# A change to a kernel

A Trainium2 kernel in Tile. Each change is traced through the code before it is run; then its result is given, and at the end why.

## The inputs

From the reference program:

~~~python
D_MODEL = 1024
BATCH = 1
SEQ = 1024
DEPTH = 1
D_FF = 2816
F_GROUPS = 4
F_GROUP_CH = 128
F_WIDTH = F_GROUPS * F_GROUP_CH
DA_HEADS = 4
DA_HEAD_DIM = 64
DA_V_DIM = 2 * DA_HEAD_DIM
QK_WIDTH = DA_HEADS * 2 * DA_HEAD_DIM
V_WIDTH = DA_HEADS * DA_V_DIM
GATE_WIDTH = 2 * D_MODEL
IN_WIDTH = F_WIDTH + 2 * QK_WIDTH + V_WIDTH + GATE_WIDTH
REL_BUCKETS = 32
REL_MAX_DIST = 128
Q_BLOCK = 128
NORM_EPS = 1e-6
SUBLN_EPS = 1e-5
kernel_name = "hybrid_fnet_diffattn_macaron_encoder"
_drawn_inputs = setup_inputs
def setup_inputs(seed: int = 0) -> dict:
    key = jax.random.key(seed)
    ks = jax.random.split(key, 24)
    L, D = DEPTH, D_MODEL
    nrm = lambda k, shape, fan_in: jax.random.normal(k, shape, jnp.float32) * fan_in ** -0.5
    gain = lambda k, shape: 1.0 + 0.02 * jax.random.normal(k, shape, jnp.float32)
    return {
        "x": jax.random.normal(ks[0], (BATCH, SEQ, D), jnp.float32),
        "positions": jnp.broadcast_to(jnp.arange(SEQ, dtype=jnp.int32), (BATCH, SEQ)),
        "rel_bias": 0.1 * jax.random.normal(ks[1], (REL_BUCKETS, DA_HEADS), jnp.float32),
        "ffn1_norm": gain(ks[2], (L, D)),
        "ffn1_wg": nrm(ks[3], (L, D, D_FF), D),
        "ffn1_wu": nrm(ks[4], (L, D, D_FF), D),
        "ffn1_wd": nrm(ks[5], (L, D_FF, D), D_FF),
        "mix_norm": gain(ks[6], (L, D)),
        "w_in": nrm(ks[7], (L, D, IN_WIDTH), D),
        "lambda_q1": 0.1 * jax.random.normal(ks[8], (L, DA_HEAD_DIM), jnp.float32),
        "lambda_k1": 0.1 * jax.random.normal(ks[9], (L, DA_HEAD_DIM), jnp.float32),
        "lambda_q2": 0.1 * jax.random.normal(ks[10], (L, DA_HEAD_DIM), jnp.float32),
        "lambda_k2": 0.1 * jax.random.normal(ks[11], (L, DA_HEAD_DIM), jnp.float32),
        "subln_g": gain(ks[12], (L, DA_V_DIM)),
        "w_fourier_out": nrm(ks[13], (L, F_WIDTH, D), F_WIDTH),
        "w_attn_out": nrm(ks[14], (L, V_WIDTH, D), V_WIDTH),
        "w_out": nrm(ks[15], (L, D, D), D),
        "ffn2_norm": gain(ks[16], (L, D)),
        "ffn2_wg": nrm(ks[17], (L, D, D_FF), D),
        "ffn2_wu": nrm(ks[18], (L, D, D_FF), D),
        "ffn2_wd": nrm(ks[19], (L, D_FF, D), D_FF),
        "final_norm": gain(ks[20], (D,)),
    }
def setup_inputs(seed=0):
    import zlib
    import numpy as np
    out = dict(_drawn_inputs(seed))
    spreads = {}
    factors = {'rel_bias': 3.061,
     'ffn1_norm': 5.818,
     'mix_norm': 3.354,
     'lambda_k1': 8.0,
     'lambda_q2': 8.0,
     'subln_g': 164.471,
     'ffn2_norm': 27.487,
     'final_norm': 25.805}
    for name, (base, spread) in spreads.items():
        noise = np.random.default_rng([zlib.crc32(name.encode()), seed]).standard_normal(out[name].shape)
        drawn = base * np.exp(spread * noise) if base else spread * noise
        out[name] = __import__('jax').numpy.asarray(drawn.astype(out[name].dtype))
    for name, factor in factors.items():
        out[name] = (out[name] * factor).astype(out[name].dtype)
    return out
~~~

## The kernel

This version passes the check below. Parts that the changes do not touch are left out, as marked.

~~~python
from contextlib import ExitStack
import numpy as np
import concourse.bass as bass
import concourse.tile as tile
from concourse import mybir
from concourse.masks import make_identity
from concourse._compat import with_exitstack
F32 = mybir.dt.float32
F32R = mybir.dt.float32r
I32 = mybir.dt.int32
AF = mybir.ActivationFunctionType
ALU = mybir.AluOpType
AX = mybir.AxisListType
PSUM = bass.MemoryType.PSUM
DRAM = bass.MemoryType.DRAM
P = 128
S = 1024
D = 1024
DT = D // P
TT = S // P
HS = S // 2
DFF = 2816
NF = DFF // P
H = 4
NB = 32
PITCH = 2048
EPS = 1e-6
SUB_EPS = 1e-5
LAMBDA_INIT = 0.2
THRESHOLDS = (12, 16, 23, 32, 46, 64, 91)
CHUNKS = (2, 4, 4, 4, 4, 4)
HEAD_ROWS = P * (PITCH + 1) + 64
GEN0 = H * HEAD_ROWS
BIAS_SIZE = GEN0 + H * 4 * P * PITCH
@with_exitstack
def encoder_layer(ctx: ExitStack, tc: tile.TileContext, a: dict, out: bass.AP):
    nc = tc.nc
    pe, act, dve, pool, sp = nc.tensor, nc.scalar, nc.vector, nc.gpsimd, nc.sync
    cst = ctx.enter_context(tc.tile_pool(name="cst", bufs=1))
    big = ctx.enter_context(tc.tile_pool(name="big", bufs=1))
    psum = ctx.enter_context(tc.tile_pool(name="psum", bufs=1, space=PSUM))
    dram = ctx.enter_context(tc.tile_pool(name="dram", bufs=1, space=DRAM))
    uid = [0]
    def nm(s):
        uid[0] += 1
        return f"{s}_{uid[0]}"
    def T(pool_, tag, shape, dt=F32, bufs=None):
        kw = {} if bufs is None else {"bufs": bufs}
        return pool_.tile(shape, dt, tag=tag, name=nm(tag), **kw)
    def bank():
        return T(psum, "b", [P, 512], F32, 4)
    def banks2():
        return T(psum, "A", [P, 1024], F32, 2)
    def raw():
        return T(big, "raw", [P, 1024], F32, 3)
    def wtile():
        return T(big, "w", [P, 1024], F32R, 4)
    ident = cst.tile([P, P], F32, name="ident")
    make_identity(nc, ident)
    eps6 = cst.tile([P, 1], F32, name="eps6")
    dve.memset(eps6, EPS)
    eps5 = cst.tile([P, 1], F32, name="eps5")
    dve.memset(eps5, SUB_EPS)
    def split(src, hi, lo, hi_eng=None):
        act.activation(hi, src, AF.Copy)
        dve.tensor_tensor(out=lo, in0=src, in1=hi, op=ALU.subtract)
    def load_w(src):
        r = raw()
        sp.dma_start(out=r, in_=src)
        hi, lo = wtile(), wtile()
        split(r, hi, lo)
        return hi, lo
    small = [0]
    def col(n=1):
        return T(cst, "col", [P, n], F32, 16)
    def rstd_of(ss, scale, eps_t, n=1):
        s = col(n)
        act.activation(s, ss, AF.Sqrt, scale=scale, bias=eps_t)
        r = col(n)
        dve.reciprocal(out=r, in_=s)
        return r
    def normed(xt, gain):
        y = raw()
        ss = col()
        act.activation(y, xt, AF.Square, accum_out=ss)
        r = rstd_of(ss, 1.0 / D, eps6)
        dve.scalar_tensor_tensor(out=y, in0=xt, scalar=r[:, 0:1], in1=gain, op0=ALU.mult, op1=ALU.mult)
        return y
    def to_xn(y, t, xh, xl):
        hh, c = t // 4, (t % 4) * P
        for q in range(2):
            pt = bank()
            for j in range(4):
                pe.transpose(pt[:, j * P:(j + 1) * P], y[:, (4 * q + j) * P:(4 * q + j + 1) * P], ident)
            p3 = pt.rearrange("p (j c) -> p j c", j=4)
            split(p3, xh[hh][:, 4 * q:4 * q + 4, c:c + P], xl[hh][:, 4 * q:4 * q + 4, c:c + P])
    def new_xn():
        xh = [T(big, f"xh{i}", [P, DT, HS], F32R) for i in range(2)]
        xl = [T(big, f"xl{i}", [P, DT, HS], F32R) for i in range(2)]
        return xh, xl
    def proj_half(ps, wh, wl, xh, xl, hh):
        n = 0
        for d in range(DT):
            cs = slice(d * P, (d + 1) * P)
            for w, xx in ((wh, xh), (wh, xl), (wl, xh)):
                pe.matmul(ps, lhsT=w[:, cs], rhs=xx[hh][:, d, :], start=(n == 0), stop=(n == 3 * DT - 1))
                n += 1
    def proj_full(ps, wh, wl, xh, xl):
        n = 0
        for d in range(DT):
            cs = slice(d * P, (d + 1) * P)
            for w, xx in ((wh, xh), (wh, xl), (wl, xh)):
                for hh in range(2):
                    pe.matmul(ps[:, hh * HS:(hh + 1) * HS], lhsT=w[:, cs], rhs=xx[hh][:, d, :],
                              start=(n == 0), stop=(n == 3 * DT - 1))
                n += 1
    def load_gain(src):
        g = T(big, "gain", [P, D], F32)
        sp.dma_start(out=g, in_=src.rearrange("(o d) -> o d", o=1).broadcast_to([P, D]))
        return g
    def ffn(fp, xs, xh, xl, wg, wu, wd, done, middle=None):
        f0 = 0
        for ci, nf in enumerate(CHUNKS):
            hts, wds = [], []
            for j in range(nf):
                f = f0 + j
                gh, gl = load_w(wg[f])
                uh, ul = load_w(wu[f])
                pg, pu = banks2(), banks2()
                hh_t, hl_t = T(fp, f"h{2 * j}", [P, S], F32R), T(fp, f"h{2 * j + 1}", [P, S], F32R)
                if f == 0:
                    for hh in range(2):
                        hs = slice(hh * HS, (hh + 1) * HS)
                        proj_half(pg[:, hs], gh, gl, xh, xl, hh)
                        proj_half(pu[:, hs], uh, ul, xh, xl, hh)
                else:
                    proj_full(pg, gh, gl, xh, xl)
                    proj_full(pu, uh, ul, xh, xl)
                for hh in range(2):
                    hs = slice(hh * HS, (hh + 1) * HS)
                    s = T(fp, "ht", [P, HS], F32, 3)
                    act.activation(s, pg[:, hs], AF.Silu)
                    dve.tensor_tensor(out=s, in0=s, in1=pu[:, hs], op=ALU.mult)
                    split(s, hh_t[:, hs], hl_t[:, hs])
                hts.append((hh_t, hl_t))
                r = raw()
                sp.dma_start(out=r, in_=wd[f * P:(f + 1) * P, :])
                dh, dl = T(fp, f"d{2 * j}", [P, D], F32R), T(fp, f"d{2 * j + 1}", [P, D], F32R)
                split(r, dh, dl)
                wds.append((dh, dl))
                if middle is not None and f == 0:
                    middle()
            last = ci == len(CHUNKS) - 1
            for t in range(TT):
                cs = slice(t * P, (t + 1) * P)
                pd = [bank(), bank()]
                n = 0
                for j in range(nf):
                    for hx, wx in ((0, 0), (0, 1), (1, 0)):
                        for nh in range(2):
                            pe.matmul(pd[nh], lhsT=hts[j][hx][:, cs], rhs=wds[j][wx][:, nh * 512:(nh + 1) * 512],
                                      start=(n == 0), stop=(n == 3 * nf - 1))
                        n += 1
                for nh in range(2):
                    ns = slice(nh * 512, (nh + 1) * 512)
                    dve.scalar_tensor_tensor(out=xs[t][:, ns], in0=pd[nh], scalar=0.5, in1=xs[t][:, ns],
                                             op0=ALU.mult, op1=ALU.add)
                if last:
                    done(t)
            f0 += nf
    bias_d = dram.tile([BIAS_SIZE], F32, name="bias_d")
    gtab_d = dram.tile([H, PITCH], F32, name="gtab_d")
    x1_d = dram.tile([S, D], F32, name="x1_d")
    pos = a["positions"]
    flag = cst.tile([1, 1], I32, name="flag")
    def dap(t, off, dims):
        base = t[tuple([slice(None)] * len(t.shape))]
        return bass.AP(tensor=base.tensor, offset=base.offset + off, ap=dims)
    def limbs(p, n, tag):
        hi = cst.tile([P, n], F32, name=nm("lhi"), tag=f"lhi{tag}")
        lo = cst.tile([P, n], F32, name=nm("llo"), tag=f"llo{tag}")
        ti = T(fpool, "bp", [P, 16], I32, 8)[:, 0:n]
        dve.tensor_scalar(out=ti, in0=p, scalar1=16, scalar2=None, op0=ALU.arith_shift_right)
        dve.tensor_copy(out=hi, in_=ti)
        ti2 = T(fpool, "bp", [P, 16], I32, 8)[:, 0:n]
        dve.tensor_scalar(out=ti2, in0=p, scalar1=65535, scalar2=None, op0=ALU.bitwise_and)
        dve.tensor_copy(out=lo, in_=ti2)
        return hi, lo
    def bias_prepare():
# ... lines 190 to 204 left out
        off = cst.tile([P, 1], F32, name="off")
# ... lines 206 to 209 left out
        anyoff = cst.tile([1, 1], F32, name="anyoff")
        dve.reduce_max(out=anyoff, in_=ptb[0:1, 0:P], axis=AX.X)
        dve.tensor_copy(out=flag, in_=anyoff)
        rb = cst.tile([NB, H], F32, name="rb")
        pool.dma_start(out=rb, in_=a["rel_bias"])
        oh = big.tile([NB, PITCH // 2], F32, tag="raw", name="oh0", bufs=3)
        pool.dma_start(out=oh, in_=a["onehot"][:, 0:1024])
        oh1 = big.tile([NB, PITCH // 2], F32, tag="raw", name="oh1", bufs=3)
# ... lines 218 to 232 left out
    def bias_general(gp, ph, pl):
        rv = nc.values_load(flag[0:1, 0:1], engines=[mybir.EngineType.DVE, mybir.EngineType.SP],
                            min_val=0, max_val=1)
# ... lines 236 to 276 left out
        return rv
    def load_bias(bt, rv, h, i):
        fast = h * HEAD_ROWS + (896 - P * i) + 127
        gen = GEN0 + (h * 4 + i // 2) * P * PITCH + (i % 2) * 1024
        two = dap(bias_d, fast, [[gen - fast, 2], [PITCH, P], [1, S]])
        sp.dma_start(out=bt, in_=two[bass.ds(rv, 1)].rearrange("o p c -> p (o c)"))
    fp = tc.tile_pool(name="ffn1", bufs=1)
# ... lines 284 to 287 left out
        sp.dma_start(out=xt, in_=a["x"][t * P:(t + 1) * P, :])
# ... lines 289 to 291 left out
    xh, xl = new_xn()
    for t in range(TT):
        to_xn(normed(xs[t], gain), t, xh, xl)
    state = {}
    def middle():
        ph, pl = bias_prepare()
        state["rv"] = bias_general(fpool, ph, pl)
    state["gain"] = load_gain(a["mix_norm"])
    state["xn"] = None
    def done1(t):
        sp.dma_start(out=x1_d[t * P:(t + 1) * P, :], in_=xs[t])
        y = normed(xs[t], state["gain"])
        if state["xn"] is None:
            state["xn"] = new_xn()
        to_xn(y, t, *state["xn"])
    ffn(fpool, xs, xh, xl, a["ffn1_wg"], a["ffn1_wu"], a["ffn1_wd"], done1, middle)
    rv = state["rv"]
    xh, xl = state["xn"]
    fp.__exit__(None, None, None)
    ap_ = tc.tile_pool(name="attn", bufs=1)
    apool = ap_.__enter__()
    lv = T(big, "raw", [P, 4, 64], F32, 3)
    for j, name in enumerate(("lambda_q1", "lambda_k1", "lambda_q2", "lambda_k2")):
        sp.dma_start(out=lv[:, j, :], in_=a[name].rearrange("(o d) -> o d", o=1).broadcast_to([P, 64]))
    lsum = cst.tile([P, 2], F32, name="lsum")
# ... lines 317 to 319 left out
    lexp = cst.tile([P, 2], F32, name="lexp")
    act.activation(lexp, lsum, AF.Exp)
    nlam = cst.tile([P, 1], F32, name="nlam")
# ... lines 323 to 325 left out
    sp.dma_start(out=sg, in_=a["subln_g"].rearrange("(o d) -> o d", o=1).broadcast_to([P, P]))
    dve.tensor_scalar(out=sg, in0=sg, scalar1=1.0 - LAMBDA_INIT, scalar2=None, op0=ALU.mult)
    o_s = [None] * H
    oss = cst.tile([P, H * TT], F32, name="oss")
    stk = [None] * H
    def proj_steps(h):
        par = 6 * (h % 2)
        kinds = {}
        q1, q2 = T(apool, f"m{par}", [P, S], F32R), T(apool, f"m{par + 1}", [P, S], F32R)
        kh1, kh2 = T(apool, f"m{par + 2}", [P, S], F32R), T(apool, f"m{par + 3}", [P, S], F32R)
        kl1, kl2 = T(apool, f"m{par + 4}", [P, S], F32R), T(apool, f"m{par + 5}", [P, S], F32R)
        stk[h] = [q1, q2, kh1, kh2, kl1, kl2, None]
        L, U = slice(0, 64), slice(64, 128)
        wh, wl = load_w(a["w_in"][h])
        for hh in range(2):
            hs = slice(hh * HS, (hh + 1) * HS)
            ps = bank()
            proj_half(ps, wh, wl, xh, xl, hh)
            act.activation(q1[L, hs], ps[L, :], AF.Copy, scale=0.125)
            act.activation(q2[U, hs], ps[U, :], AF.Copy, scale=0.125)
            dve.scalar_tensor_tensor(out=q1[U, hs], in0=ps[L, :], scalar=0.125, in1=q1[L, hs],
                                     op0=ALU.mult, op1=ALU.subtract)
            dve.scalar_tensor_tensor(out=q2[L, hs], in0=ps[U, :], scalar=0.125, in1=q2[U, hs],
                                     op0=ALU.mult, op1=ALU.subtract)
            yield
        wh, wl = load_w(a["w_in"][4 + h])
        for hh in range(2):
            hs = slice(hh * HS, (hh + 1) * HS)
            ps = bank()
            proj_half(ps, wh, wl, xh, xl, hh)
            for src, kh, kl in ((L, kh1, kl1), (U, kh2, kl2)):
                for dst in (L, U):
                    act.activation(kh[dst, hs], ps[src, :], AF.Copy)
                for dst in (L, U):
                    dve.tensor_tensor(out=kl[dst, hs], in0=ps[src, :], in1=kh[src, hs], op=ALU.subtract)
            yield
    def proj_v(h):
        wh, wl = load_w(a["w_in"][8 + h])
        vt = T(apool, "v", [P, TT, 2 * P], F32R)
        stk[h][6] = vt
        for hh in range(2):
            ps = bank()
            proj_half(ps, wh, wl, xh, xl, hh)
            vT = T(apool, "vT", [P, HS])
            act.activation(vT, ps, AF.Copy)
            pt = bank()
            for j in range(4):
                pe.transpose(pt[:, j * P:(j + 1) * P], vT[:, j * P:(j + 1) * P], ident)
            p3 = pt.rearrange("p (j c) -> p j c", j=4)
            split(p3, vt[:, 4 * hh:4 * hh + 4, 0:P], vt[:, 4 * hh:4 * hh + 4, P:2 * P])
            yield
    def att_scores(h, i):
        q1, q2, kh1, kh2, kl1, kl2, vt = stk[h]
        cs = slice(i * P, (i + 1) * P)
        bt = T(apool, "bt", [P, S], F32, 2)
        load_bias(bt, rv, h, i)
        s1 = T(apool, "s1", [P, S], F32, 2)
        ls = []
        for c, (q, kh, kl, dst) in enumerate(((q1, kh1, kl1, s1), (q2, kh2, kl2, bt))):
            ps = banks2()
            for n, kk in enumerate((kh, kl)):
                for nh in range(2):
                    ns = slice(nh * 512, (nh + 1) * 512)
                    pe.matmul(ps[:, ns], lhsT=q[:, cs], rhs=kk[:, ns], start=(n == 0), stop=(n == 1))
            mx = col()
            dve.tensor_tensor_reduce(out=dst, in0=ps, in1=bt, scale=1.0, scalar=-3.0e38,
                                     op0=ALU.add, op1=ALU.max, accum_out=mx)
            nmx = col()
            dve.tensor_scalar(out=nmx, in0=mx, scalar1=-1.0, scalar2=None, op0=ALU.mult)
            l = col()
            act.activation(dst, dst, AF.Exp, bias=nmx[:, 0:1], scale=1.0, accum_out=l)
            ls.append(l)
        r1 = col()
        dve.reciprocal(out=r1, in_=ls[0])
        r2 = col()
        dve.reciprocal(out=r2, in_=ls[1])
        c = col()
        dve.scalar_tensor_tensor(out=c, in0=ls[0], scalar=r2[:, 0:1], in1=nlam, op0=ALU.mult, op1=ALU.mult)
        dve.scalar_tensor_tensor(out=s1, in0=bt, scalar=c[:, 0:1], in1=s1, op0=ALU.mult, op1=ALU.add)
        return s1, r1
    def att_out(h, i, s1, r1):
        vt = stk[h][6]
        if o_s[h] is None:
            o_s[h] = T(big, f"x{h}", [P, TT, P])
        where, first = (big, "x") , 4
        if h == H - 1:
            where, first = (apool, "m"), 0
        dth = T(where[0], f"{where[1]}{first + 2 * (i % 2)}", [P, TT, P], F32R)
        dtl = T(where[0], f"{where[1]}{first + 2 * (i % 2) + 1}", [P, TT, P], F32R)
        for q in range(2):
            pt = bank()
            for j in range(4):
                pe.transpose(pt[:, j * P:(j + 1) * P], s1[:, (4 * q + j) * P:(4 * q + j + 1) * P], ident)
            p3 = pt.rearrange("p (j c) -> p j c", j=4)
            split(p3, dth[:, 4 * q:4 * q + 4, :], dtl[:, 4 * q:4 * q + 4, :])
        po = bank()
        n = 0
        for k in range(TT):
            for dd in (dth, dtl):
                pe.matmul(po[:, 0:2 * P], lhsT=dd[:, k, :], rhs=vt[:, k, :], start=(n == 0), stop=(n == 2 * TT - 1))
                n += 1
        o = o_s[h][:, i, :]
        act.activation(o, po[:, 0:P], AF.Copy, scale=r1[:, 0:1])
        dve.scalar_tensor_tensor(out=o, in0=po[:, P:2 * P], scalar=r1[:, 0:1], in1=o, op0=ALU.mult, op1=ALU.add)
        junk = T(apool, "junk", [P, P])
        dve.tensor_tensor_reduce(out=junk, in0=o, in1=o, scale=1.0, scalar=0.0, op0=ALU.mult, op1=ALU.add,
                                 accum_out=oss[:, h * TT + i:h * TT + i + 1])
    ut = []
    def u_steps():
        for pr in range(2):
            ra, rb_ = raw(), raw()
            sp.dma_start(out=ra, in_=a["w_u"][2 * pr])
            sp.dma_start(out=rb_, in_=a["w_u"][2 * pr + 1])
            parts = []
            for kind in range(2):
                f = T(apool, f"m{4 + kind}", [P, DT, 2, 64])
                r3 = ra.rearrange("p (d g c) -> p d g c", d=DT, g=2)
                q3 = rb_.rearrange("p (d g c) -> p d g c", d=DT, g=2)
                dve.tensor_tensor(out=f, in0=r3, in1=q3, op=ALU.add if kind == 0 else ALU.subtract)
                dve.tensor_copy(out=f[:, :, :, 0:1], in_=(r3 if kind == 0 else q3)[:, :, :, 0:1])
                hi, lo = wtile(), wtile()
                ff = f.rearrange("p d g c -> p (d g c)")
                split(ff, hi, lo)
                u = T(big, f"x{4 + 2 * pr + kind}", [P, S])
                for hh in range(2):
                    ps = bank()
                    proj_half(ps, hi, lo, xh, xl, hh)
                    act.activation(u[:, hh * HS:(hh + 1) * HS], ps, AF.Copy)
                    yield
                parts.append(u)
            ut.append(parts)
    for _ in proj_steps(0):
        pass
    pend = None
    for h in range(H):
        nxt = proj_steps(h + 1) if h + 1 < H else u_steps()
        for i in range(TT):
            cur = (h, i, *att_scores(h, i))
            if i > 0:
                next(nxt, None)
            if pend is not None:
                att_out(*pend)
            if i == 0:
                for _ in proj_v(h):
                    pass
            pend = cur
        for _ in nxt:
            pass
    att_out(*pend)
    ap_.__exit__(None, None, None)
    mp_ = tc.tile_pool(name="mix", bufs=1)
    mp = mp_.__enter__()
    def ybt(j, dt=F32):
        return T(mp, f"yb{j}", [P, HS], dt)
    def yat(j, dt=F32):
        return T(mp, f"ya{j}", [P, HS], dt)
    def ot(j, dt=F32):
        return T(mp, f"ot{j}", [P, HS], dt)
# ... lines 484 to 494 left out
    chan = []
    for kind in range(2):
# ... lines 497 to 514 left out
        pt = bank()
# ... lines 516 to 531 left out
        ps = bank()
# ... lines 533 to 544 left out
    A, NY = [], []
# ... lines 546 to 557 left out
    ya = [[None, None] for _ in range(DT)]
    pn = bank()
    ybslot = [0]
    for half in range(2):
        wf = []
        for g in range(4):
            r = T(big, "raw", [P, 512], F32, 3)
            sp.dma_start(out=r, in_=a["w_fourier_out"][g * P:(g + 1) * P, half * 512:(half + 1) * 512])
            wt_ = T(big, "w", [P, 2, 512], F32R, 4)
            split(r, wt_[:, 0, :], wt_[:, 1, :])
            wf.append(wt_)
        cw = []
        for kind, mats, grps in ((1, (0, 1, 2, 3), (0, 1, 2, 3)), (0, (0, 1), (0, 1)), (0, (0, 1), (2, 3)),
# ... lines 571 to 573 left out
            for m_, g in zip(mats, grps):
                ms = slice(m_ * P, (m_ + 1) * P)
                for cpart, wpart in ((0, 0), (0, 1), (1, 0)):
                    pe.matmul(ps, lhsT=chan[kind][cpart][:, ms], rhs=wf[g][:, wpart, :],
# ... lines 578 to 587 left out
        for dmh in range(4):
# ... lines 589 to 606 left out
            dve.tensor_tensor(out=y0, in0=pp, in1=qs, op=ALU.subtract)
            dve.tensor_tensor(out=y1[:, 1:HS], in0=pp[:, HS - 1:0:-1], in1=qs[:, HS - 1:0:-1], op=ALU.add)
            dve.tensor_copy(out=y1[:, 0:1], in_=pn[:, 2 * dm:2 * dm + 1])
            ya[dm] = [y0, y1]
    rs = rstd_of(oss, 1.0 / P, eps5, H * TT)
    oT = []
    for h in range(H):
        hi = T(big, f"x{4 + h}", [P, S], F32R)
        if h == 0:
            lo = [ot(0, F32R), ot(1, F32R)]
# ... lines 617 to 619 left out
        for hh in range(2):
# ... lines 621 to 627 left out
            split(pt, hi[:, hh * HS:(hh + 1) * HS], lo[hh])
        oT.append((hi, lo))
    yb = [[None, None] for _ in range(DT)]
    for dm2 in range(4):
        wh, wl = load_w(a["w_attn_out"][dm2])
        for k in range(2):
            dm = 2 * dm2 + k
            for hh in range(2):
                ps = bank()
# ... lines 637 to 646 left out
    x2 = [None] * TT
    gain2 = load_gain(a["ffn2_norm"])
    xh2 = [None, None]
    xl2 = [None, None]
    for hh in range(2):
        merged = []
        for dm in range(DT):
            ah, al = load_w(a["w_in"][12 + dm])
            bh, bl = load_w(a["w_in"][20 + dm])
            pg = banks2()
            proj_half(pg[:, 0:512], ah, al, xh, xl, hh)
            proj_half(pg[:, 512:1024], bh, bl, xh, xl, hh)
            sa, sb = ot(2 + 2 * (dm % 2)), ot(3 + 2 * (dm % 2))
            for s, y, half in ((sa, ya[dm][hh], 0), (sb, yb[dm][hh], 1)):
                act.activation(s, pg[:, half * 512:half * 512 + 512], AF.Sigmoid)
                dve.tensor_tensor(out=s, in0=s, in1=y, op=ALU.mult)
            m = sa
# ... lines 664 to 671 left out
        for nh in range(2):
            pd = [bank() for _ in range(4)]
            ns = slice(nh * 512, (nh + 1) * 512)
            for dm in range(DT):
                r = T(big, "raw", [P, 512], F32, 3)
                sp.dma_start(out=r, in_=a["w_out"][dm * P:(dm + 1) * P, ns])
                w_ = T(big, "w", [P, 2, 512], F32R, 4)
                split(r, w_[:, 0, :], w_[:, 1, :])
                for t in range(4):
                    cs = slice(t * P, (t + 1) * P)
                    for x_, wi in ((0, 0), (0, 1), (1, 0)):
                        pe.matmul(pd[t], lhsT=merged[dm][x_][:, cs], rhs=w_[:, wi, :],
                                  start=(dm == 0 and x_ == 0 and wi == 0), stop=(dm == DT - 1 and x_ == 1))
            for t in range(4):
                tt = 4 * hh + t
                dve.tensor_tensor(out=x2[tt][:, ns], in0=pd[t], in1=x2[tt][:, ns], op=ALU.add)
        xh2[hh] = T(big, f"xh{hh}", [P, DT, HS], F32R)
        xl2[hh] = T(big, f"xl{hh}", [P, DT, HS], F32R)
        for t in range(4):
            tt = 4 * hh + t
            to_xn(normed(x2[tt], gain2), tt, xh2, xl2)
    mp_.__exit__(None, None, None)
    with tc.tile_pool(name="ffn2", bufs=1) as fpool2:
        gain3 = load_gain(a["final_norm"])
        def done2(t):
            y = normed(x2[t], gain3)
            sp.dma_start(out=out[t * P:(t + 1) * P, :], in_=y)
        ffn(fpool2, x2, xh2, xl2, a["ffn2_wg"], a["ffn2_wu"], a["ffn2_wd"], done2)
def _bucket(rel):
    n = np.abs(rel)
    b = np.minimum(n, 8)
    for t in THRESHOLDS:
        b = b + (n >= t)
    return b + 16 * (rel > 0)
def _hi_lo(c):
    def r12(v):
        m, e = np.frexp(v)
        return np.ldexp(np.rint(m * 4096.0) / 4096.0, e)
    hi = r12(c)
    lo = r12(c - hi)
    return hi.astype(np.float32), lo.astype(np.float32)
# ... lines 713 to 719 left out
        tok.append(np.stack([v.reshape(4, P, 512) for v in _hi_lo(f(ang))]))
    scale = 1.0 / np.sqrt(float(S * P))
# ... lines 722 to 724 left out
    cc, ss = np.cos(ang) * scale, np.sin(ang) * scale
# ... lines 726 to 729 left out
    chan = np.stack([np.stack(_hi_lo(m0)), np.stack(_hi_lo(m1.reshape(P, 512)))])
    return {"onehot": onehot, "dft_tok": np.stack(tok), "dft_chan": chan}
def _tiles(w):
    n = w.shape[1] // P
    return np.ascontiguousarray(w.reshape(DT, P, n, P).transpose(2, 1, 0, 3)).reshape(n, P, DT * P)
# ... lines 735 to 739 left out
        r[k + "_wg"] = _tiles(f[k + "_wg"][0])
        r[k + "_wu"] = _tiles(f[k + "_wu"][0])
# ... lines 742 to 744 left out
    r["w_in"] = _tiles(w[:, 512:])
    u = w[:, :512].reshape(D, 4, P)
    ra = u[:, :, 0:64]
    rb = u[:, :, np.concatenate([[64], np.arange(127, 64, -1)])]
    wu = [v[:, 2 * p:2 * p + 2, :].reshape(D, P) for p in range(2) for v in (ra, rb)]
    r["w_u"] = _tiles(np.concatenate(wu, axis=1))
# ... lines 751 to 760 left out
def _build(arrays):
    import concourse.bacc as bacc
    nc = bacc.Bacc("TRN2", target_bir_lowering=False, num_devices=1)
    aps = {}
    for k, v in arrays.items():
        aps[k] = nc.dram_tensor(f"in_{k}", v.shape, mybir.dt.from_np(v.dtype), kind="ExternalInput").ap()
    o = nc.dram_tensor("out_0", (S, D), F32, kind="ExternalOutput").ap()
    with tile.TileContext(nc) as tc:
        encoder_layer(tc, aps, o)
    return nc
def kernel(**inputs):
    from concourse.bass_utils import run_bass_kernel_spmd
    arrays = _layout(inputs)
    nc = _build(arrays)
    r = run_bass_kernel_spmd(nc, [{f"in_{k}": v for k, v in arrays.items()}], core_ids=[0])
    return np.asarray(r.results[0]["out_0"]).reshape(1, S, D)
~~~

## The check

Each version is built for the chip and then run in the instruction-level simulator with its race detector on. The run must end, and the outputs must be finite and agree with the reference within bounds. A version can fail by a data race, a semaphore race, a deadlock, NaN or inf, wrong values, a read of memory that it has not written, or a refusal by the build. The simulator fills memory that was never written with NaN and refuses most reads of bytes that still belong to an earlier tile. Tile gives a tile its slot at its first write; tiles of one tag take their slots in the order in which the code first writes them, while other ready work may be reordered; a deadlock over slots is found when the kernel is built.

## Change 1, to the kernel above

~~~diff
--- before.py
+++ after.py
@@ -59,8 +59,16 @@
     make_identity(nc, ident)
     eps6 = cst.tile([P, 1], F32, name="eps6")
     dve.memset(eps6, EPS)
-    eps5 = cst.tile([P, 1], F32, name="eps5")
-    dve.memset(eps5, SUB_EPS)
+    waiting = []
+    def defer(units, fn):
+        waiting.append([units, fn])
+    def tick():
+        for w in waiting:
+            w[0] -= 1
+        due = [w for w in waiting if w[0] <= 0]
+        waiting[:] = [w for w in waiting if w[0] > 0]
+        for w in due:
+            w[1]()
     def split(src, hi, lo, hi_eng=None):
         act.activation(hi, src, AF.Copy)
         dve.tensor_tensor(out=lo, in0=src, in1=hi, op=ALU.subtract)
@@ -70,6 +78,23 @@
         hi, lo = wtile(), wtile()
         split(r, hi, lo)
         return hi, lo
+    class Stream:
+        def __init__(self):
+            self.todo, self.ready = [], []
+        def add(self, *fns):
+            self.todo.extend(fns)
+        def prepare(self):
+            if self.todo:
+                self.ready.append(self.todo.pop(0)())
+        def get(self):
+            if not self.ready:
+                self.prepare()
+            r = self.ready.pop(0)
+            self.prepare()
+            return r
+    ws = Stream()
+    def weight(src):
+        ws.add(lambda: load_w(src))
     small = [0]
     def col(n=1):
         return T(cst, "col", [P, n], F32, 16)
@@ -98,44 +123,92 @@
         xh = [T(big, f"xh{i}", [P, DT, HS], F32R) for i in range(2)]
         xl = [T(big, f"xl{i}", [P, DT, HS], F32R) for i in range(2)]
         return xh, xl
-    def proj_half(ps, wh, wl, xh, xl, hh):
+    def proj_units(ps, w, xh, xl, hh):
         n = 0
         for d in range(DT):
             cs = slice(d * P, (d + 1) * P)
-            for w, xx in ((wh, xh), (wh, xl), (wl, xh)):
-                pe.matmul(ps, lhsT=w[:, cs], rhs=xx[hh][:, d, :], start=(n == 0), stop=(n == 3 * DT - 1))
+            for wi, xx in ((0, xh), (0, xl), (1, xh)):
+                pe.matmul(ps, lhsT=w[wi][:, cs], rhs=xx[hh][:, d, :], start=(n == 0), stop=(n == 3 * DT - 1))
                 n += 1
-    def proj_full(ps, wh, wl, xh, xl):
+            if d % 2 == 1 and d < DT - 1:
+                yield
+    def proj_half(ps, w, xh, xl, hh):
+        for _ in proj_units(ps, w, xh, xl, hh):
+            pass
+        tick()
+    def proj_full(ps, w, xh, xl):
         n = 0
         for d in range(DT):
             cs = slice(d * P, (d + 1) * P)
-            for w, xx in ((wh, xh), (wh, xl), (wl, xh)):
+            for wi, xx in ((0, xh), (0, xl), (1, xh)):
                 for hh in range(2):
-                    pe.matmul(ps[:, hh * HS:(hh + 1) * HS], lhsT=w[:, cs], rhs=xx[hh][:, d, :],
+                    pe.matmul(ps[:, hh * HS:(hh + 1) * HS], lhsT=w[wi][:, cs], rhs=xx[hh][:, d, :],
                               start=(n == 0), stop=(n == 3 * DT - 1))
                 n += 1
     def load_gain(src):
         g = T(big, "gain", [P, D], F32)
         sp.dma_start(out=g, in_=src.rearrange("(o d) -> o d", o=1).broadcast_to([P, D]))
         return g
+    def load_u(pr, kind, kept):
+        if kind == 0:
+            ra, rb_ = raw(), raw()
+            sp.dma_start(out=ra, in_=a["w_u"][2 * pr])
+            sp.dma_start(out=rb_, in_=a["w_u"][2 * pr + 1])
+            kept.extend((ra, rb_))
+            f = raw()
+        else:
+            f = kept[0]
+        ra, rb_ = kept
+        c0 = (ra if kind == 0 else rb_).rearrange("p (d g c) -> p (d g) c", g=2, c=64)[:, :, 0:1]
+        dve.tensor_tensor(out=f, in0=ra, in1=rb_, op=ALU.add if kind == 0 else ALU.subtract)
+        dve.tensor_copy(out=f.rearrange("p (d g c) -> p (d g) c", g=2, c=64)[:, :, 0:1], in_=c0)
+        hi, lo = wtile(), wtile()
+        split(f, hi, lo)
+        return hi, lo
+    def order_mixer():
+        for h in range(H):
+            for j in range(3):
+                weight(a["w_in"][4 * j + h])
+        for pr in range(2):
+            kept = []
+            for kind in range(2):
+                ws.add(lambda pr=pr, kind=kind, kept=kept: load_u(pr, kind, kept))
+        for half in range(2):
+            for g in range(4):
+                ws.add(lambda half=half, g=g: load_512(a["w_fourier_out"][g * P:(g + 1) * P, half * 512:(half + 1) * 512]))
+        for j in range(4):
+            weight(a["w_attn_out"][j])
+        for hh in range(2):
+            for dm in range(DT):
+                weight(a["w_in"][12 + dm])
+                weight(a["w_in"][20 + dm])
+            for nh in range(2):
+                for dm in range(DT):
+                    ws.add(lambda nh=nh, dm=dm: load_512(a["w_out"][dm * P:(dm + 1) * P, nh * 512:(nh + 1) * 512]))
+    def load_512(src):
+        r = T(big, "raw", [P, 512], F32, 3)
+        sp.dma_start(out=r, in_=src)
+        w_ = T(big, "w", [P, 2, 512], F32R, 4)
+        split(r, w_[:, 0, :], w_[:, 1, :])
+        return w_[:, 0, :], w_[:, 1, :]
     def ffn(fp, xs, xh, xl, wg, wu, wd, done, middle=None):
         f0 = 0
         for ci, nf in enumerate(CHUNKS):
             hts, wds = [], []
             for j in range(nf):
                 f = f0 + j
-                gh, gl = load_w(wg[f])
-                uh, ul = load_w(wu[f])
                 pg, pu = banks2(), banks2()
                 hh_t, hl_t = T(fp, f"h{2 * j}", [P, S], F32R), T(fp, f"h{2 * j + 1}", [P, S], F32R)
                 if f == 0:
+                    w2 = []
                     for hh in range(2):
-                        hs = slice(hh * HS, (hh + 1) * HS)
-                        proj_half(pg[:, hs], gh, gl, xh, xl, hh)
-                        proj_half(pu[:, hs], uh, ul, xh, xl, hh)
+                        for k, ps in enumerate((pg, pu)):
+                            if hh == 0:
+                                w2.append(ws.get())
+                            proj_half(ps[:, hh * HS:(hh + 1) * HS], w2[k], xh, xl, hh)
                 else:
-                    proj_full(pg, gh, gl, xh, xl)
-                    proj_full(pu, uh, ul, xh, xl)
+                    proj_full(pg, ws.get(), xh, xl)
+                    proj_full(pu, ws.get(), xh, xl)
                 for hh in range(2):
                     hs = slice(hh * HS, (hh + 1) * HS)
                     s = T(fp, "ht", [P, HS], F32, 3)
@@ -165,6 +238,7 @@
                     ns = slice(nh * 512, (nh + 1) * 512)
                     dve.scalar_tensor_tensor(out=xs[t][:, ns], in0=pd[nh], scalar=0.5, in1=xs[t][:, ns],
                                              op0=ALU.mult, op1=ALU.add)
+                tick()
                 if last:
                     done(t)
             f0 += nf
@@ -293,6 +367,12 @@
     for t in range(TT):
         to_xn(normed(xs[t], gain), t, xh, xl)
     state = {}
+    for k in ("1", "2"):
+        for f in range(NF):
+            weight(a[f"ffn{k}_wg"][f])
+            weight(a[f"ffn{k}_wu"][f])
+        if k == "1":
+            order_mixer()
     def middle():
         ph, pl = bias_prepare()
         state["rv"] = bias_general(fpool, ph, pl)
@@ -303,7 +383,7 @@
         y = normed(xs[t], state["gain"])
         if state["xn"] is None:
             state["xn"] = new_xn()
-        to_xn(y, t, *state["xn"])
+        defer(2, lambda: to_xn(y, t, *state["xn"]))
     ffn(fpool, xs, xh, xl, a["ffn1_wg"], a["ffn1_wu"], a["ffn1_wd"], done1, middle)
     rv = state["rv"]
     xh, xl = state["xn"]
@@ -327,151 +407,176 @@
     dve.tensor_scalar(out=sg, in0=sg, scalar1=1.0 - LAMBDA_INIT, scalar2=None, op0=ALU.mult)
     o_s = [None] * H
     oss = cst.tile([P, H * TT], F32, name="oss")
-    stk = [None] * H
-    def proj_steps(h):
-        par = 6 * (h % 2)
-        kinds = {}
-        q1, q2 = T(apool, f"m{par}", [P, S], F32R), T(apool, f"m{par + 1}", [P, S], F32R)
-        kh1, kh2 = T(apool, f"m{par + 2}", [P, S], F32R), T(apool, f"m{par + 3}", [P, S], F32R)
-        kl1, kl2 = T(apool, f"m{par + 4}", [P, S], F32R), T(apool, f"m{par + 5}", [P, S], F32R)
-        stk[h] = [q1, q2, kh1, kh2, kl1, kl2, None]
-        L, U = slice(0, 64), slice(64, 128)
-        wh, wl = load_w(a["w_in"][h])
+    l1s = cst.tile([P, H * TT], F32, name="l1s")
+    stk, vTs = [None] * H, [None] * H
+    L, U = slice(0, 64), slice(64, 128)
+    def new_stacks(h):
+        stk[h] = [T(apool, f"m{6 * (h % 2) + j}", [P, S], F32R) for j in range(6)] + [None]
+    def q_evac(h, hh, ps):
+        q1, q2 = stk[h][0:2]
+        hs = slice(hh * HS, (hh + 1) * HS)
+        for q, hi, lo in ((q1, L, U), (q2, U, L)):
+            act.activation(q[hi, hs], ps[hi, :], AF.Copy, scale=0.125)
+            dve.scalar_tensor_tensor(out=q[lo, hs], in0=ps[hi, :], scalar=0.125, in1=q[hi, hs],
+                                     op0=ALU.mult, op1=ALU.subtract)
+    def k_evac(h, hh, ps):
+        hs = slice(hh * HS, (hh + 1) * HS)
+        for src, oth, kh, kl in ((L, U, stk[h][2], stk[h][4]), (U, L, stk[h][3], stk[h][5])):
+            act.activation(kh[src, hs], ps[src, :], AF.Copy)
+            dve.tensor_tensor(out=kl[src, hs], in0=ps[src, :], in1=kh[src, hs], op=ALU.subtract)
+            act.activation(kh[oth, hs], ps[src, :], AF.Copy)
+            act.activation(kl[oth, hs], kl[src, hs], AF.Copy)
+    def qk_units(h):
+        new_stacks(h)
+        for evac in (q_evac, k_evac):
+            w = ws.get()
+            for hh in range(2):
+                ps = bank()
+                yield from proj_units(ps, w, xh, xl, hh)
+                evac(h, hh, ps)
+                yield
+    def v_units(h):
+        w = ws.get()
+        vTs[h] = T(apool, "vT", [P, S])
         for hh in range(2):
-            hs = slice(hh * HS, (hh + 1) * HS)
             ps = bank()
-            proj_half(ps, wh, wl, xh, xl, hh)
-            act.activation(q1[L, hs], ps[L, :], AF.Copy, scale=0.125)
-            act.activation(q2[U, hs], ps[U, :], AF.Copy, scale=0.125)
-            dve.scalar_tensor_tensor(out=q1[U, hs], in0=ps[L, :], scalar=0.125, in1=q1[L, hs],
-                                     op0=ALU.mult, op1=ALU.subtract)
-            dve.scalar_tensor_tensor(out=q2[L, hs], in0=ps[U, :], scalar=0.125, in1=q2[U, hs],
-                                     op0=ALU.mult, op1=ALU.subtract)
+            yield from proj_units(ps, w, xh, xl, hh)
+            act.activation(vTs[h][:, hh * HS:(hh + 1) * HS], ps, AF.Copy)
             yield
-        wh, wl = load_w(a["w_in"][4 + h])
-        for hh in range(2):
-            hs = slice(hh * HS, (hh + 1) * HS)
-            ps = bank()
-            proj_half(ps, wh, wl, xh, xl, hh)
-            for src, kh, kl in ((L, kh1, kl1), (U, kh2, kl2)):
-                for dst in (L, U):
-                    act.activation(kh[dst, hs], ps[src, :], AF.Copy)
-                for dst in (L, U):
-                    dve.tensor_tensor(out=kl[dst, hs], in0=ps[src, :], in1=kh[src, hs], op=ALU.subtract)
-            yield
-    def proj_v(h):
-        wh, wl = load_w(a["w_in"][8 + h])
+    def v_turn(h):
         vt = T(apool, "v", [P, TT, 2 * P], F32R)
         stk[h][6] = vt
         for hh in range(2):
-            ps = bank()
-            proj_half(ps, wh, wl, xh, xl, hh)
-            vT = T(apool, "vT", [P, HS])
-            act.activation(vT, ps, AF.Copy)
             pt = bank()
             for j in range(4):
-                pe.transpose(pt[:, j * P:(j + 1) * P], vT[:, j * P:(j + 1) * P], ident)
+                c = (4 * hh + j) * P
+                pe.transpose(pt[:, j * P:(j + 1) * P], vTs[h][:, c:c + P], ident)
             p3 = pt.rearrange("p (j c) -> p j c", j=4)
             split(p3, vt[:, 4 * hh:4 * hh + 4, 0:P], vt[:, 4 * hh:4 * hh + 4, P:2 * P])
-            yield
-    def att_scores(h, i):
-        q1, q2, kh1, kh2, kl1, kl2, vt = stk[h]
-        cs = slice(i * P, (i + 1) * P)
-        bt = T(apool, "bt", [P, S], F32, 2)
-        load_bias(bt, rv, h, i)
-        s1 = T(apool, "s1", [P, S], F32, 2)
-        ls = []
-        for c, (q, kh, kl, dst) in enumerate(((q1, kh1, kl1, s1), (q2, kh2, kl2, bt))):
-            ps = banks2()
-            for n, kk in enumerate((kh, kl)):
-                for nh in range(2):
-                    ns = slice(nh * 512, (nh + 1) * 512)
-                    pe.matmul(ps[:, ns], lhsT=q[:, cs], rhs=kk[:, ns], start=(n == 0), stop=(n == 1))
-            mx = col()
-            dve.tensor_tensor_reduce(out=dst, in0=ps, in1=bt, scale=1.0, scalar=-3.0e38,
-                                     op0=ALU.add, op1=ALU.max, accum_out=mx)
-            nmx = col()
-            dve.tensor_scalar(out=nmx, in0=mx, scalar1=-1.0, scalar2=None, op0=ALU.mult)
-            l = col()
-            act.activation(dst, dst, AF.Exp, bias=nmx[:, 0:1], scale=1.0, accum_out=l)
-            ls.append(l)
-        r1 = col()
-        dve.reciprocal(out=r1, in_=ls[0])
-        r2 = col()
-        dve.reciprocal(out=r2, in_=ls[1])
-        c = col()
-        dve.scalar_tensor_tensor(out=c, in0=ls[0], scalar=r2[:, 0:1], in1=nlam, op0=ALU.mult, op1=ALU.mult)
-        dve.scalar_tensor_tensor(out=s1, in0=bt, scalar=c[:, 0:1], in1=s1, op0=ALU.mult, op1=ALU.add)
-        return s1, r1
-    def att_out(h, i, s1, r1):
-        vt = stk[h][6]
-        if o_s[h] is None:
-            o_s[h] = T(big, f"x{h}", [P, TT, P])
-        where, first = (big, "x") , 4
-        if h == H - 1:
-            where, first = (apool, "m"), 0
-        dth = T(where[0], f"{where[1]}{first + 2 * (i % 2)}", [P, TT, P], F32R)
-        dtl = T(where[0], f"{where[1]}{first + 2 * (i % 2) + 1}", [P, TT, P], F32R)
+    ut = [[None, None], [None, None]]
+    def u_units():
+        for pr in range(2):
+            for kind in range(2):
+                w = ws.get()
+                u = T(big, f"x{4 + 2 * pr + kind}", [P, S])
+                ut[pr][kind] = u
+                for hh in range(2):
+                    ps = bank()
+                    yield from proj_units(ps, w, xh, xl, hh)
+                    act.activation(u[:, hh * HS:(hh + 1) * HS], ps, AF.Copy)
+                    yield
+    bts, sms, dts = {}, {}, {}
+    def get_bias(g):
+        bts[g] = T(apool, "bt", [P, S], F32, 2)
+        load_bias(bts[g], rv, *divmod(g, TT))
+    def scores(g, c):
+        h, i = divmod(g, TT)
+        q, kh, kl = stk[h][c], stk[h][2 + c], stk[h][4 + c]
+        if c == 0:
+            sms[g] = [T(apool, "s1", [P, S], F32, 2)]
+        dst = sms[g][0] if c == 0 else bts[g]
+        ps = banks2()
+        for n, kk in enumerate((kh, kl)):
+            for nh in range(2):
+                ns = slice(nh * 512, (nh + 1) * 512)
+                pe.matmul(ps[:, ns], lhsT=q[:, i * P:(i + 1) * P], rhs=kk[:, ns], start=(n == 0), stop=(n == 1))
+        mx = col()
+        dve.tensor_tensor_reduce(out=dst, in0=ps, in1=bts[g], scale=1.0, scalar=-3.0e38,
+                                 op0=ALU.add, op1=ALU.max, accum_out=mx)
+        nmx = col()
+        dve.tensor_scalar(out=nmx, in0=mx, scalar1=-1.0, scalar2=None, op0=ALU.mult)
+        l = l1s[:, g:g + 1] if c == 0 else col()
+        act.activation(dst, dst, AF.Exp, bias=nmx[:, 0:1], scale=1.0, accum_out=l)
+        if c == 1:
+            r2, cc = col(), col()
+            dve.reciprocal(out=r2, in_=l)
+            dve.scalar_tensor_tensor(out=cc, in0=l1s[:, g:g + 1], scalar=r2[:, 0:1], in1=nlam,
+                                     op0=ALU.mult, op1=ALU.mult)
+            s1 = sms[g][0]
+            dve.scalar_tensor_tensor(out=s1, in0=bts[g], scalar=cc[:, 0:1], in1=s1, op0=ALU.mult, op1=ALU.add)
+    def turn(g):
+        h, i = divmod(g, TT)
+        s1 = sms.pop(g)[0]
+        if h < H - 1:
+            dth, dtl = (T(big, f"x{4 + 2 * (i % 2) + j}", [P, TT, P], F32R) for j in range(2))
+        else:
+            dth, dtl = (T(apool, f"m{2 * (i % 2) + j}", [P, TT, P], F32R) for j in range(2))
+        dts[g] = (dth, dtl)
         for q in range(2):
             pt = bank()
             for j in range(4):
                 pe.transpose(pt[:, j * P:(j + 1) * P], s1[:, (4 * q + j) * P:(4 * q + j + 1) * P], ident)
             p3 = pt.rearrange("p (j c) -> p j c", j=4)
             split(p3, dth[:, 4 * q:4 * q + 4, :], dtl[:, 4 * q:4 * q + 4, :])
+    def weigh(g):
+        h, i = divmod(g, TT)
+        vt = stk[h][6]
+        if o_s[h] is None:
+            o_s[h] = T(big, f"x{h}", [P, TT, P])
         po = bank()
         n = 0
         for k in range(TT):
-            for dd in (dth, dtl):
+            for dd in dts[g]:
                 pe.matmul(po[:, 0:2 * P], lhsT=dd[:, k, :], rhs=vt[:, k, :], start=(n == 0), stop=(n == 2 * TT - 1))
                 n += 1
+        dts.pop(g)
         o = o_s[h][:, i, :]
-        act.activation(o, po[:, 0:P], AF.Copy, scale=r1[:, 0:1])
-        dve.scalar_tensor_tensor(out=o, in0=po[:, P:2 * P], scalar=r1[:, 0:1], in1=o, op0=ALU.mult, op1=ALU.add)
-        junk = T(apool, "junk", [P, P])
-        dve.tensor_tensor_reduce(out=junk, in0=o, in1=o, scale=1.0, scalar=0.0, op0=ALU.mult, op1=ALU.add,
-                                 accum_out=oss[:, h * TT + i:h * TT + i + 1])
-    ut = []
-    def u_steps():
-        for pr in range(2):
-            ra, rb_ = raw(), raw()
-            sp.dma_start(out=ra, in_=a["w_u"][2 * pr])
-            sp.dma_start(out=rb_, in_=a["w_u"][2 * pr + 1])
-            parts = []
-            for kind in range(2):
-                f = T(apool, f"m{4 + kind}", [P, DT, 2, 64])
-                r3 = ra.rearrange("p (d g c) -> p d g c", d=DT, g=2)
-                q3 = rb_.rearrange("p (d g c) -> p d g c", d=DT, g=2)
-                dve.tensor_tensor(out=f, in0=r3, in1=q3, op=ALU.add if kind == 0 else ALU.subtract)
-                dve.tensor_copy(out=f[:, :, :, 0:1], in_=(r3 if kind == 0 else q3)[:, :, :, 0:1])
-                hi, lo = wtile(), wtile()
-                ff = f.rearrange("p d g c -> p (d g c)")
-                split(ff, hi, lo)
-                u = T(big, f"x{4 + 2 * pr + kind}", [P, S])
-                for hh in range(2):
-                    ps = bank()
-                    proj_half(ps, hi, lo, xh, xl, hh)
-                    act.activation(u[:, hh * HS:(hh + 1) * HS], ps, AF.Copy)
-                    yield
-                parts.append(u)
-            ut.append(parts)
-    for _ in proj_steps(0):
+        act.activation(o, po[:, 0:P], AF.Copy)
+        dve.tensor_tensor(out=o, in0=po[:, P:2 * P], in1=o, op=ALU.add)
+        dve.tensor_tensor_reduce(out=po[:, 2 * P:3 * P], in0=o, in1=o, scale=1.0, scalar=0.0, op0=ALU.mult,
+                                 op1=ALU.add, accum_out=oss[:, g:g + 1])
+    new_stacks(0)
+    w2 = []
+    for hh in range(2):
+        for k, evac in enumerate((q_evac, k_evac)):
+            if hh == 0:
+                w2.append(ws.get())
+            ps = bank()
+            proj_half(ps, w2[k], xh, xl, hh)
+            evac(0, hh, ps)
+    assert not waiting
+    def head_units(h):
+        if h == 0:
+            yield from v_units(0)
+            v_turn(0)
+        if h + 1 < H:
+            yield from qk_units(h + 1)
+            yield from v_units(h + 1)
+        else:
+            yield from u_units()
+    units = None
+    def fill(n):
+        for _ in range(n):
+            next(units, None)
+    get_bias(0)
+    NG = H * TT
+    for g in range(NG + 2):
+        h, i = divmod(g, TT)
+        if i == 0 and h < H:
+            if units is not None:
+                for _ in units:
+                    pass
+            units = head_units(h)
+        per = 2 if h == 0 else 1
+        if g + 1 < NG:
+            get_bias(g + 1)
+        if g < NG:
+            scores(g, 0)
+        fill(1)
+        if 0 <= g - 1 < NG:
+            turn(g - 1)
+        if h == 0:
+            fill(1)
+        if g < NG:
+            scores(g, 1)
+        fill(1)
+        if 0 <= g - 2:
+            weigh(g - 2)
+            if (g - 2) % TT == TT - 1 and g < NG:
+                v_turn(h)
+        fill(1)
+    for _ in units:
         pass
-    pend = None
-    for h in range(H):
-        nxt = proj_steps(h + 1) if h + 1 < H else u_steps()
-        for i in range(TT):
-            cur = (h, i, *att_scores(h, i))
-            if i > 0:
-                next(nxt, None)
-            if pend is not None:
-                att_out(*pend)
-            if i == 0:
-                for _ in proj_v(h):
-                    pass
-            pend = cur
-        for _ in nxt:
-            pass
-    att_out(*pend)
     ap_.__exit__(None, None, None)
     mp_ = tc.tile_pool(name="mix", bufs=1)
     mp = mp_.__enter__()
@@ -559,13 +664,7 @@
     pn = bank()
     ybslot = [0]
     for half in range(2):
-        wf = []
-        for g in range(4):
-            r = T(big, "raw", [P, 512], F32, 3)
-            sp.dma_start(out=r, in_=a["w_fourier_out"][g * P:(g + 1) * P, half * 512:(half + 1) * 512])
-            wt_ = T(big, "w", [P, 2, 512], F32R, 4)
-            split(r, wt_[:, 0, :], wt_[:, 1, :])
-            wf.append(wt_)
+        wf = [ws.get() for g in range(4)]
         cw = []
         for kind, mats, grps in ((1, (0, 1, 2, 3), (0, 1, 2, 3)), (0, (0, 1), (0, 1)), (0, (0, 1), (2, 3)),
                                  (0, (2, 3), (0, 1)), (0, (2, 3), (2, 3))):
@@ -574,7 +673,7 @@
             for m_, g in zip(mats, grps):
                 ms = slice(m_ * P, (m_ + 1) * P)
                 for cpart, wpart in ((0, 0), (0, 1), (1, 0)):
-                    pe.matmul(ps, lhsT=chan[kind][cpart][:, ms], rhs=wf[g][:, wpart, :],
+                    pe.matmul(ps, lhsT=chan[kind][cpart][:, ms], rhs=wf[g][wpart],
                               start=(n == 0), stop=(n == tot - 1))
                     n += 1
             if ybslot[0] < 16:
@@ -608,7 +707,12 @@
             dve.tensor_tensor(out=y1[:, 1:HS], in0=pp[:, HS - 1:0:-1], in1=qs[:, HS - 1:0:-1], op=ALU.add)
             dve.tensor_copy(out=y1[:, 0:1], in_=pn[:, 2 * dm:2 * dm + 1])
             ya[dm] = [y0, y1]
-    rs = rstd_of(oss, 1.0 / P, eps5, H * TT)
+    dve.tensor_tensor(out=l1s, in0=l1s, in1=l1s, op=ALU.mult)
+    dve.tensor_scalar(out=l1s, in0=l1s, scalar1=SUB_EPS, scalar2=None, op0=ALU.mult)
+    dve.scalar_tensor_tensor(out=oss, in0=oss, scalar=1.0 / P, in1=l1s, op0=ALU.mult, op1=ALU.add)
+    rs = cst.tile([P, H * TT], F32, name="rs")
+    act.activation(rs, oss, AF.Sqrt)
+    dve.reciprocal(out=rs, in_=rs)
     oT = []
     for h in range(H):
         hi = T(big, f"x{4 + h}", [P, S], F32R)
@@ -629,7 +733,7 @@
         oT.append((hi, lo))
     yb = [[None, None] for _ in range(DT)]
     for dm2 in range(4):
-        wh, wl = load_w(a["w_attn_out"][dm2])
+        wh, wl = ws.get()
         for k in range(2):
             dm = 2 * dm2 + k
             for hh in range(2):
@@ -651,11 +755,9 @@
     for hh in range(2):
         merged = []
         for dm in range(DT):
-            ah, al = load_w(a["w_in"][12 + dm])
-            bh, bl = load_w(a["w_in"][20 + dm])
             pg = banks2()
-            proj_half(pg[:, 0:512], ah, al, xh, xl, hh)
-            proj_half(pg[:, 512:1024], bh, bl, xh, xl, hh)
+            proj_half(pg[:, 0:512], ws.get(), xh, xl, hh)
+            proj_half(pg[:, 512:1024], ws.get(), xh, xl, hh)
             sa, sb = ot(2 + 2 * (dm % 2)), ot(3 + 2 * (dm % 2))
             for s, y, half in ((sa, ya[dm][hh], 0), (sb, yb[dm][hh], 1)):
                 act.activation(s, pg[:, half * 512:half * 512 + 512], AF.Sigmoid)
@@ -673,14 +775,11 @@
             pd = [bank() for _ in range(4)]
             ns = slice(nh * 512, (nh + 1) * 512)
             for dm in range(DT):
-                r = T(big, "raw", [P, 512], F32, 3)
-                sp.dma_start(out=r, in_=a["w_out"][dm * P:(dm + 1) * P, ns])
-                w_ = T(big, "w", [P, 2, 512], F32R, 4)
-                split(r, w_[:, 0, :], w_[:, 1, :])
+                w_ = ws.get()
                 for t in range(4):
                     cs = slice(t * P, (t + 1) * P)
                     for x_, wi in ((0, 0), (0, 1), (1, 0)):
-                        pe.matmul(pd[t], lhsT=merged[dm][x_][:, cs], rhs=w_[:, wi, :],
+                        pe.matmul(pd[t], lhsT=merged[dm][x_][:, cs], rhs=w_[wi],
                                   start=(dm == 0 and x_ == 0 and wi == 0), stop=(dm == DT - 1 and x_ == 1))
             for t in range(4):
                 tt = 4 * hh + t
@@ -689,7 +788,8 @@
         xl2[hh] = T(big, f"xl{hh}", [P, DT, HS], F32R)
         for t in range(4):
             tt = 4 * hh + t
-            to_xn(normed(x2[tt], gain2), tt, xh2, xl2)
+            y = normed(x2[tt], gain2)
+            defer(2 + t, lambda y=y, tt=tt: to_xn(y, tt, xh2, xl2))
     mp_.__exit__(None, None, None)
     with tc.tile_pool(name="ffn2", bufs=1) as fpool2:
         gain3 = load_gain(a["final_norm"])
~~~

### Trace

1. Hunks in diff order.
 - `eps5` goes; `waiting`, `defer`, `tick` arrive (no buffers).
 - `Stream`, `ws`, `weight`: each `get` also prepares one further load (tags "raw" 3, "w" 4).
 - `proj_units`, `proj_half` (ends with `tick()`), `proj_full` take `w` as a pair.
 - `load_u`, `order_mixer`, `load_512`: tags "raw", "w".
 - `ffn`: weights from `ws`; `f == 0` loops hh, then k; `tick()` after every t.
 - The stream is filled for ffn1, the mixer and ffn2; `done1` defers `to_xn` by 2.
 - Attention rewritten: tags "m0".."m11", "vT" (now [P,S]), "v", "bt", "s1", "x0".."x7"; `l1s` in cst; "junk" replaced by `po[:, 2P:3P]`.
 - Fourier, attn_out, gate and w_out weights come from `ws`; `rs` is computed from `oss` and `l1s`.
 - The second norm defers `to_xn(y, tt, xh2, xl2)` by `2 + t`.

2. Does the stream hand out weights in consumption order? ffn1 takes wg[f], wu[f] for f = 0..21. The mixer list is w_in[h], w_in[4+h], w_in[8+h] per head; the code takes q0, k0 in the opening loop, v0 in `head_units(0)`, then q1, k1, v1 and so on. Then come four u pairs, 2×4 `w_fourier_out`, 4 `w_attn_out`, and per hh 8 pairs of w_in and 16 `w_out`. This matches the gets one for one, including ffn2's wg[0], wu[0] at the end.

3. `load_u` in place: for kind 0, f is a third raw and column 0 is taken from ra. For kind 1, `f = kept[0]` is ra, so ra ← ra − rb, then column 0 is taken from rb. The removed code copied `q3` (rb) for kind 1. The values are equal.

4. `done1` deferral: does the lambda bind late? `y` and `t` are locals of one `done1` call, so each closure has its own. In the last chunk `tick()` precedes `done(t)`: `done1(0)` sets 2, t=1 leaves 1, t=2 fires `to_xn` for t=0 before y2 is made. After t=7, token tiles 6 and 7 wait with counts 1 and 2. The opening attention loop has `for hh` outside and k inside: the tick after (0, q) fires tile 6 and the tick after (0, k) fires tile 7. Only then do the hh=1 calls read `xh[1]`. `assert not waiting` holds. Slots of "raw": y6, y7, lv, then w_in[4]'s raw; lv's readers precede it, so a slot frees without a cycle.

5. Attention fills. Head 0: `v_units(0)` is 8 units, and `v_turn(0)` runs on the ninth `next`. Fills are 4 per g, so by `weigh(0)` in g=2 eleven have run; `vt` is written first. Head 0 has 8+16+8 = 32 units for 8×4 fills; heads 1 and 2 have 24 for 8×3. `v_turn(h)` runs at g=9, 17, 25, after `weigh(g-2)` of the old head's last block and before the new head's first weigh at g=10, 18, 26.

6. Could a u tile displace a dth still needed? Head 2's last blocks use x4, x5 (i=6) and x6, x7 (i=7). The first u write to x4 needs four fills, so it falls in g=25, while `weigh(22)` is in g=24. x6 comes much later than `weigh(23)` in g=25. For head 3, turn uses m0..m3, and head 2's q and k were last read at g=23. No conflict.

7. New operands. `act.activation(kl[oth, hs], kl[src, hs])` is SBUF to SBUF with starts 0 and 64. `tensor_tensor_reduce` into `po[:, 256:384]` is a 4-byte VectorE write to PSUM, which the Trainium skill's PSUM page allows, with both inputs in SBUF. Normalisation: o is now l1 times the former o, and `l1s` becomes eps·l1², so sqrt(mean o² + eps·l1²) cancels l1. Agreed. vT grows by 2 KiB per partition and junk frees 512 B; the total cannot be formed from the printed lines.

8. `wf` holds four "w" slots; the fourth get prepares half 1's first, whose split waits for a release. The release needs only the printed matmuls of that half. Whether the left-out token_dft lines use "w" while one prefetched slot is held is not visible, so nothing rests on it.

9. Second norm, mixer hh=0: tiles 0..3 are deferred with 2..5. Four `y` want three raw slots: y3 needs y0's release by `to_xn(y0)`, traced after the second `proj_half` of hh=1. Its transposes need y0 and a "b" bank, not w_in[20], so they are ready work and can go ahead. y1's release then serves w_in[20]'s raw in the same way. Sixteen ticks occur in hh=1, and only `xh2[0]` and `xl2[0]` are written, which nobody there reads. No missing data on this trip.

10. Second norm, mixer hh=1: tiles 4, 5, 6, 7 are deferred with 2, 3, 4, 5. What ticks follow? Next come `mp_.__exit__`, `load_gain`, and `ffn`, whose f=0 body calls in order:
 - (hh 0, pg): reads `xh2[0]`; tick leaves 1, 2, 3, 4.
 - (hh 0, pu): reads `xh2[0]`; tick fires tile 4, which writes `xh2[1][:, :, 0:128]`; 1, 2, 3 remain.
 - (hh 1, pg): `rhs=xx[hh][:, d, :]` reads all 512 columns of `xh2[1]` and `xl2[1]`; its tick, after the matmuls, fires tile 5.
 - (hh 1, pu): reads all 512 columns; its tick fires tile 6.
 Tile 7 is left with 1 and fires only at the first `tick()` in the t loop, after f=1's `proj_full` as well.

11. Is there any earlier writer of columns 128:512 of the new `xh2[1]`? `xh2[hh] = T(big, f"xh{hh}", ...)` is a fresh tile in the tag where the mixer's `xh[1]` lived, and only `to_xn` writes it. At the third call, in traced order, columns 128:512 have no write at all. Tile derives orders from the traced accesses, so the late `to_xn` writes are ordered after these reads, not before them. The slot's bytes there still belong to the old `xh[1]`. In step 4 exactly two tiles wait for the two hh=0 calls; here four wait, with counts up to 5.

12. Could slots deadlock first at this point? y7 waits for y4, released by tile 4's transposes. wu[0]'s raw follows and takes y5's slot after tile 5's transposes, which need only y5 and a bank. Tile 5's splits wait for the pg hh=1 matmuls, which need wg[0], loaded ahead. y7 keeps one raw slot until the t loop while two others circulate. No cycle is found.

13. Ranking. The certain fault is step 11: it is fixed by the traced order, not by timing. An unseen slot conflict (step 8) is only possible. The forecast is that ffn2's first f=0 projection for hh=1 reads columns of `xh2[1]` and `xl2[1]` not yet written and still owned by the earlier tile, and the simulator refuses that read.

Verdict before the run: it reads memory that it has not written, or goes out of bounds (chance of passing: 3 in 100).

### Result

The version read memory that it had not written, or went out of bounds.

~~~text
RuntimeError: Attempt to read data for sbuf tensor xh1_1755_12218 (id: 1304) accessed memory that's potentially conflicting with
  - xh1_552_5769 (line 49, id: 418)
~~~

## Trying a fix

Steps 10 and 11 found this: `xh1_1755_12218` (id 1304) is the new `xh2[1]`, and `xh1_552_5769` (line 49, id 418) the earlier tile of tag "xh1". All four transfers must fire within the two ticks of `ffn`'s hh=0 calls; `done1`'s two waiting ones already fire within those of the opening attention loop's hh=0 calls.

~~~diff
--- before.py
+++ after.py
@@ -790,5 +790,5 @@
             tt = 4 * hh + t
             y = normed(x2[tt], gain2)
-            defer(2 + t, lambda y=y, tt=tt: to_xn(y, tt, xh2, xl2))
+            defer(2 + t if hh == 0 else 1 + t // 2, lambda y=y, tt=tt: to_xn(y, tt, xh2, xl2))
     mp_.__exit__(None, None, None)
     with tc.tile_pool(name="ffn2", bufs=1) as fpool2:
~~~

Counts 1, 1, 2, 2 trace tiles 4 and 5 after the first hh=0 projection and 6 and 7 after the second, so every column is written before hh=1 reads it. The main risk is a slot cycle: y7 waits for y4, and wg[1]'s split waits for hh=1. The transposes and splits need neither, and the opening attention loop has the same shape and built. A later fault, hidden so far, remains possible. Chance of passing: 87 in 100.

The patched version passed the check.

The patched version passed, so no slot cycle and no further fault appeared; it was not run on a chip. The patch cures the fault and gives up part of the delay: tiles 4 to 7 go from 2, 3, 4, 5 ticks to 1, 1, 2, 2. The cause's "must fire within the two ticks" is too strict: calling `to_xn` at once in the mixer would also come before the hh = 1 reads.

## Why change 1 failed

The deciding rule is the simulator's refusal to read bytes that still belong to an earlier tile, together with the code's trace order: Tile orders only traced accesses, so a write traced later cannot serve the read.

On a chip (not run) the matmul would multiply the old tile's values, since the late `to_xn` is ordered after the read: wrong output.

The former kernel called `to_xn` at once, so every column was written before ffn2 began.

The trace in hindsight. Steps 10 and 11 decided it; recounted, they hold.

Step 13 holds too. The message names an `xh1` tile because for each d `proj_half` reads `xh` before `xl`, and the run stops at the first refused read; the same columns of `xl2[1]` are unwritten by the same count.

Step 8 rested on the left-out lines and stayed open. The patched version keeps that prefetch and passed, so the held slot made no deadlock. Steps 9 and 12 argued slots without seeing the builder; both versions were built and run, so no build-time slot deadlock came first.

To carry over. When producers are deferred by a count of ticks, compare each count with the ticks that fall before the first read of the bytes which that producer writes, at every place the deferral drains. Here the counts were 2, 3, 4 and 5 and only two ticks fell before the hh = 1 read, where the first norm's two waiting tiles had 1 and 2 left. The number of tiles does not decide it: the patch still defers four.
